# A change to a kernel

A Trainium2 kernel in raw Bass. Each change is traced through the code before it is run; then its result is given, and at the end why.

## The inputs

From the reference program:

~~~python
D_MODEL = 1024
BATCH = 1
SEQ = 256
DEPTH = 1
PLE_DIM = 256
D_FF = 2816
EPS = 1e-6
ATT_HEADS = 8
ATT_HEAD_DIM = 64
KV_LATENT = 128
IDX_HEADS = 8
IDX_HEAD_DIM = 64
TOPK_MAX = 256
Q_BLOCK = 128
ATT_SCALE = ATT_HEAD_DIM ** -0.5
IDX_W_SCALE = (IDX_HEADS ** -0.5) * (IDX_HEAD_DIM ** -0.5)
REL_BUCKETS = 32
REL_MAX_DIST = 128
HG_HEADS = 4
HG_KEY_DIM = 128
HG_VAL_DIM = 128
CHUNK = 64
ATT_WIDTH = ATT_HEADS * ATT_HEAD_DIM
IDX_Q_WIDTH = IDX_HEADS * IDX_HEAD_DIM
HG_KW = HG_HEADS * HG_KEY_DIM
HG_VW = HG_HEADS * HG_VAL_DIM
IN_SPLITS = (ATT_WIDTH, KV_LATENT, IDX_Q_WIDTH, IDX_HEAD_DIM, IDX_HEADS, HG_KW, HG_KW, HG_VW, HG_VW, D_MODEL, D_MODEL)
N_IN = sum(IN_SPLITS)
SSD_EXPAND = 2
SSD_INNER = SSD_EXPAND * D_MODEL
SSD_HEAD_DIM = 64
SSD_HEADS = SSD_INNER // SSD_HEAD_DIM
SSD_GROUPS = 4
SSD_HPG = SSD_HEADS // SSD_GROUPS
SSD_STATE = 128
SSD_CONV = 4
SSD_XBC = SSD_INNER + 2 * SSD_GROUPS * SSD_STATE
SCONV_DIM = D_MODEL
SCONV_K = 3
IN_DIM = sum(IN_SIZES)
def setup_inputs(seed=0):
    out = dict(first_inputs(seed))
    for name, value in second_inputs(seed + 1).items():
        if name != "x":
            out[name + "_2"] = value
    return out
def setup_inputs(seed=0):
    import zlib
    import numpy as np
    out = dict(_drawn_inputs(seed))
    spreads = {}
    factors = {'kv_norm_g': 3.156,
     'b_gate': 8.0,
     'ffn2_post_g': 3.496,
     'ple_pre_g': 4.611,
     'ssd_conv_b_2': 8.0,
     'd_skip_2': 3.402,
     'ssd_norm_w_2': 3.984,
     'norm_ffn_w_2': 2.725}
    for name, (base, spread) in spreads.items():
        noise = np.random.default_rng([zlib.crc32(name.encode()), seed]).standard_normal(out[name].shape)
        drawn = base * np.exp(spread * noise) if base else spread * noise
        out[name] = __import__('jax').numpy.asarray(drawn.astype(out[name].dtype))
    for name, factor in factors.items():
        out[name] = (out[name] * factor).astype(out[name].dtype)
    return out
~~~

## The kernel

This version passes the check below. Parts that the changes do not touch are left out, as marked.

~~~python
from contextlib import ExitStack
import math
import numpy as np
import concourse.bass as bass
from concourse import mybir
F32 = mybir.dt.float32
F32R = mybir.dt.float32r
U32 = mybir.dt.uint32
ALU = mybir.AluOpType
ACT = mybir.ActivationFunctionType
AX = mybir.AxisListType
P = 128
T = 256
NT = T // P
D = 1024
# ... lines 16 to 19 left out
HEADS, HEAD_DIM, LATENT = 8, 64, 128
# ... lines 21 to 34 left out
RING = 3
# ... lines 36 to 45 left out
BASE = {}
N_UNITS = 0
for _name, _n in PARTS:
    BASE[_name] = N_UNITS
# ... lines 50 to 63 left out
NREL = 384
# ... lines 65 to 67 left out
    at, out = 0, {}
# ... lines 69 to 72 left out
def in_series():
    out = {}
    def add(name, members):
        before = 0
# ... lines 77 to 79 left out
    turned = ["_n0", "_n1", "_m1", "_n2", "_n3", "_n4", "_m2", "_n5"]
# ... lines 81 to 97 left out
def build(nc, stream, small, consts, bgate, posts, xin, pin, out):
    ctx = ExitStack()
    with ctx:
        sems = {}
        series = SERIES
        def S(name):
            name = series.get(name, (name, 0))[0]
            if name not in sems:
                sems[name] = ctx.enter_context(nc.semaphore(name))
            return sems[name]
        def W(name, n):
            return S(name), n + series.get(name, (name, 0))[1]
# ... lines 110 to 117 left out
        post = sb("post", [P, D])
# ... lines 119 to 121 left out
        st = sb("st", [P, 64])
        half = sb("half", [P, 8])
        ps = ctx.enter_context(nc.psum_tensor("ps", [P, 8, 512], F32))
# ... lines 125 to 130 left out
        ident = C("ident")
# ... lines 132 to 134 left out
        def at(phase, name, shape, dt=F32, over=None):
            size = 4 * int(np.prod(shape[1:]))
            off = top.get(phase, 0) if over is None else over
            if over is None:
                top[phase] = off + size
                assert off + size <= room, (phase, name, off + size, room)
            t = nc.alloc_sbuf_tensor_at(f"{phase}_{name}", shape, dt, offset=base + off)
            return t
        def here(phase):
            return top.get(phase, 0)
        def scratch(phase):
            return at(phase, "hn", [P, NT, D])
        hn_f = scratch("f")
        sil = at("f", "sil", [P, NT, FCH])
        prod = at("f", "prod", [P, NT, FCH])
        hTh = at("f", "hTh", [P, 2, T], F32R)
        hTl = at("f", "hTl", [P, 2, T], F32R)
# ... lines 152 to 157 stand in the diff
        hn_m = scratch("m")
        qiT = at("m", "qiT", [P, PAIRS, T])
# ... lines 160 to 168 left out
        ybh = at("m", "ybh", [P, 4, T], F32R)
        ybl = at("m", "ybl", [P, 4, T], F32R)
        yah = at("m", "yah", [P, 4, T], F32R)
        yal = at("m", "yal", [P, 4, T], F32R)
        gates = at("m", "gates", [P, NT, D])
        gates_a = [vv, sgh]
# ... lines 175 to 190 left out
        lg = [nc.alloc_sbuf_tensor_at("m_lg0", [P, HEADS, P], F32, offset=base + qa_at),
              at("m", "lg1", [P, HEADS, T], over=r_at + 2 * 8192)]
        pT = at("m", "pT", [P, NT, HEADS, P], over=r_at + 3 * 8192)
        relu = [hn_m[:, 0, 0:384].rearrange("p (a b) -> p a b", a=3), hn_m[:, 0, 512:896].rearrange("p (a b) -> p a b", a=3)]
        hn_s = scratch("s")
# ... lines 196 to 215 left out
        rscr = nc.dram_tensor("rel_scratch", (HEADS, NREL), F32).ap()
# ... lines 217 to 220 left out
        def _(sp):
# ... lines 222 to 243 left out
            for t in range(NT):
                sp.wait_ge(*W("final_ready", t + 1))
                sp.dma_start(out[t * P:(t + 1) * P, :], hn_f[:, t, :]).then_inc(S("out_written"), 16)
            sp.wait_ge(*W("out_written", 16 * NT))
        @block.gpsimd
        def _(pool):
            count = [0]
            def link(ins):
                count[0] += 1
# ... lines 253 to 261 stand in the diff
                link(pool.tensor_scalar(st[:, a:b], st[:, a:b], f / width, f * EPS, ALU.mult, ALU.add))
                pool.tensor_tensor(st[:, a:b], st[:, a:b], half[:, 0:b - a], ALU.pow).then_inc(S(name), 1)
            def rstd(n, a, scale=1.0):
                for t in range(NT):
# ... lines 266 to 276 stand in the diff
            pool.tensor_tensor(st[:, 8:12], st[:, 8:12], half[:, 0:4], ALU.pow).then_inc(S("rstd_kv"), 1)
# ... lines 278 to 281 left out
            src = rscr[:, 0:T]
            src = bass.AP(tensor=src.tensor, offset=src.offset, ap=[[1, P], [NREL, HEADS], [1, T]])
            pool.dma_start(bias[:, :, :], src).then_inc(S("bias_loaded"), 16)
            for t in range(NT):
# ... lines 286 to 301 stand in the diff
            rstd("n6", 0)
        @block.tensor
        def _(pe):
            drained = {}
            def take(banks, by):
                for b in banks:
                    for name, n in drained.get(b, []):
                        pe.wait_ge(*W(name, n))
                    drained[b] = by
                return banks
            def begin(u, reg=None):
                pe.wait_ge(*W("lo_ready", u + 1))
            def three(o, a, b, start, stop, swap=False):
                (ah, al), (bh, bl) = a, b
                pe.matmul(o, ah, bh, start=start, stop=False)
                pe.matmul(o, ah, bl, start=False, stop=False)
                return pe.matmul(o, al, bh, start=False, stop=stop)
            def w(slot, a, b):
                return whi[slot][:, a:b], wlo[slot][:, a:b]
            def acts(hl, k, t=None):
                hi, lo = hl
                if t is None:
# ... lines 324 to 330 stand in the diff
                    if t and early:
                        ins.then_inc(S(early), 1)
                    if t and between:
# ... lines 334 to 339 stand in the diff
                    if n == nk - 1 and bias_row is not None:
# ... lines 341 to 350 stand in the diff
                s = u % RING
                for j in range(2):
                    for k in range(KD):
                        if ready and j == 0:
                            pe.wait_ge(*W(ready, k + 1))
                        c = k * 256 + j * P
                        ins = three(ps[:, bank, j * T:(j + 1) * T], w(s, c, c + P), acts(yT, k), k == 0, k == KD - 1)
                ins.then_inc(S("unit_used"), 1)
            def turn_pair(j, bank, ready, src, name):
                take([bank], [(f"ylo_{name}", 2 * (j + 1))])
                if ready:
                    pe.wait_ge(*W(*ready))
# ... lines 363 to 380 left out
            def turn_half(half_, banks, ready, src, name):
                turn_pair(2 * half_, banks[0], ready, src, name)
                turn_pair(2 * half_ + 1, banks[1], None, src, name)
            def ffn(f):
                u0 = BASE[f"ffn{f}"]
                name = NET_NORM[f]
                acc, gu, tr = [4, 5, 6, 7], [0, 1], 2
                TRN = S(f"tr_done{f}")
                def up(s, half_, banks, between=None):
                    for t in range(NT):
# ... lines 391 to 396 stand in the diff
                    return ins
                def turn_hidden():
                    for k in range(2):
                        for t in range(NT):
                            ins = pe.transpose(ps[:, tr, (k * NT + t) * P:(k * NT + t + 1) * P],
                                               prod[:, t, k * P:(k + 1) * P], ident)
                    ins.then_inc(TRN, 1)
                def down(s, first, between=None):
# ... lines 405 to 412 left out
                    ins.then_inc(S("unit_used"), 1)
                def last_down(s):
# ... lines 415 to 422 left out
                    ins.then_inc(S("unit_used"), 1)
# ... lines 424 to 426 left out
                def step(c, s0, first, between=None):
# ... lines 428 to 440 left out
                    down((s0 + 2) % RING, first, between)
                halves = {1: [("x_loaded0", 16), ("x_loaded1", 16)], 2: [("h_n2", 2), ("h_n2", 4)],
                          3: [("h_n5", 2), ("h_n5", 4)]}[f]
# ... lines 444 to 450 stand in the diff
                begin(u0 + 1)
                up((u0 + 1) % RING, 1, [4, 6])
                take(gu, [])
                take([tr], [])
                take(acc, [({1: "h_n1", 2: "h_n3", 3: "h_n6"}[f], {1: 2, 2: 4, 3: 2}[f])])
# ... lines 456 to 460 left out
                pe.wait_ge(*W("lo_ready", u0 + FFN_UNITS))
# ... lines 462 to 484 left out
            ins.then_inc(S("unit_used"), 1)
# ... lines 486 to 495 left out
            def level(n):
# ... lines 497 to 505 left out
                bs = take([4, 5], [("level_out", n + 1)])
# ... lines 507 to 532 left out
            banks = {("g_h", 0): ([2, 3], [("gh_out", 2)]), ("gate_b", 0): ([0, 1], [("gate_b_out", 2)]),
                     ("gate_b", 2): ([2, 3], [("gate_b_out", 4)]), ("gate_a", 0): ([6, 7], [("gate_a_out", 2)])}
            for n, (part, m) in enumerate(BETWEEN):
                level(n + 1)
                if m % 2 == 0:
                    bs = take(*banks[part, m])
# ... lines 539 to 553 left out
            def latent_queries(n):
                bs = take([4, 5], [("ql_out", 2 * (n + 1))])
# ... lines 556 to 564 left out
            bs = take([2, 3], [("gate_a_out", 4)])
# ... lines 566 to 568 left out
            for t in range(NT):
# ... lines 570 to 573 left out
                ins.then_inc(S("ybT_done"), 1)
            def logits(qt):
                nk = (qt + 1) * P
                for n in range(4):
                    b = take([4 + n], [("lg_out", 4 * qt + n + 1)])[0]
                    for r in range(2):
                        o, hd = ps[:, b, r * T:r * T + nk], 2 * n + r
                        pe.matmul(o, qlat[:, hd, qt * P:(qt + 1) * P], kvT[:, 0, 0:nk], start=True, stop=False)
                        ins = pe.matmul(o, C("flip"), bias[:, hd, T - nk:T], start=False, stop=True)
# ... lines 583 to 604 stand in the diff
                    for kt in range(qt + 1):
                        ins = pe.matmul(ps[:, b, :], ckvn[:, kt, :],
# ... lines 607 to 612 stand in the diff
                    a = HEAD_DIM * (hd % 2)
# ... lines 614 to 633 stand in the diff
                     {0: (1, [2, 3], ("ma_out", 8), hn_m, "m1")})
            ffn(2)
            u = BASE["ple_proj"]
            begin(u)
# ... lines 638 to 650 stand in the diff
            for part in ("s_c", "s_x", "s_b"):
# ... lines 652 to 654 left out
            for j in range(2):
                bs = take([2 * j, 2 * j + 1], [("gb_out", 2 * (j + 1))])
# ... lines 657 to 665 left out
            ins.then_inc(S("unit_used"), 1)
            for n in range(12):
# ... lines 668 to 676 left out
                elif n >= 4:
                    q, t = (n - 4) // 2, (n - 4) % 2
                    b = take([2 + n % 2], [("xdt_out", n - 3)])[0]
                    pe.wait_ge(*W("xs_ready", 4 * q + 4))
# ... lines 681 to 683 left out
            def sums_ahead(q):
                bs = take([4, 5], [("seg_sub", 8 * (q + 1)), ("cross_exp", 2 * (q + 1))])
# ... lines 686 to 701 left out
            def keys_by_queries(g, b):
                take([b], [("cb_out", 3 * (g + 1))])
# ... lines 704 to 714 stand in the diff
                    sums_ahead(q + 1)
# ... lines 716 to 731 left out
            bs = take([0, 1], [("ga_out", 2)])
# ... lines 733 to 751 left out
        def _(act):
            done = [0]
            count = [0]
            def link(ins):
                count[0] += 1
                ins.then_inc(S("act_chain"), 1)
                act.wait_ge(*W("act_chain", count[0]))
            def hi(u, slot):
                act.activation(whi[slot][:, :], raw[slot][:, :], ACT.Copy).then_inc(S("hi_ready"), 1)
            def through(part, n):
                act.wait_ge(*W("unit_used", BASE[part] + n))
            def ahead(n):
                while done[0] < min(n, N_UNITS):
                    u = done[0]
                    act.wait_ge(*W(f"raw_loaded{u % RING}", 16 * (u // RING + 1)))
                    if u >= RING:
                        act.wait_ge(*W("unit_used", u - RING + 1))
                    hi(u, u % RING)
                    done[0] += 1
            cur = [hn_f]
            def junk(t):
                return cur[0][:, t, :]
            def turned(n, g, banks, halves=(0, 1)):
                for f in range(4 * halves[0], 4 * halves[-1] + 4):
                    if f % 2 == 0:
                        act.wait_ge(*W(f"nT_{n}", f // 2 + 1))
                    src = ps[:, banks[f // 2], (f % 2) * T:(f % 2 + 1) * T]
                    sc = 1.0 if g is None else M(g)[:, f:f + 1]
                    act.activation(yTh[:, f, :], src, ACT.Copy, scale=sc).then_inc(S(f"yhi_{n}"), 1)
            def ffn(f):
                u0 = BASE[f"ffn{f}"]
# ... lines 783 to 819 left out
            def post_sums(part, units, n):
                for t in range(NT):
# ... lines 822 to 825 left out
                    act.activation(junk(t), ps[:, 4 + 2 * t:6 + 2 * t, :].rearrange("p a b -> p (a b)"), ACT.Square,
                                   accum_out=st[:, 2 + t:3 + t]).then_inc(S(f"ss_{n}"), 1)
# ... lines 828 to 844 left out
            act.activation(st[:, 40:48], st[:, 40:48], ACT.Exp).then_inc(S("lb_exp"), 1)
            act.activation(M("a_log"), M("a_log"), ACT.Exp).then_inc(S("alog_exp"), 1)
            def both(t):
                return t.rearrange("p a b -> p (a b)")
            def project(part, name, dst, fn, b):
                for m in range(2):
                    through(part, m + 1)
                    act.activation(both(dst[:, 2 * m:2 * m + 2, :]), ps[:, b + m, :], fn).then_inc(S(f"{name}_out"), 1)
# ... lines 853 to 857 left out
            for t in range(NT):
                through("kv", 1)
                act.activation(hn_m[:, t, 0:LATENT], ps[:, t, 0:LATENT], ACT.Square,
                               accum_out=st[:, 8 + t:9 + t]).then_inc(S("ss_kv"), 1)
                act.activation(hn_m[:, t, LATENT:LATENT + 64], ps[:, t, LATENT:LATENT + 64], ACT.Square,
                               accum_out=st[:, 10 + t:11 + t]).then_inc(S("ss_kv"), 1)
            act.wait_ge(*W("rel_done", 1))
            act.activation(rel8[:, :], ps[0:HEADS, 3, 0:NREL], ACT.Copy).then_inc(S("rel_ready"), 1)
# ... lines 866 to 869 left out
            act.activation(both(kvT[:, :, :]), ps[:, 2, :], ACT.Copy).then_inc(S("kvT_out"), 1)
# ... lines 871 to 878 left out
            for n in range(2):
                for hd in range(4 * n, 4 * n + 4):
                    act.wait_ge(*W("dots_done", hd + 1))
                    if hd >= 2:
                        act.wait_ge(*W("score_acc", 2 * (hd - 1)))
# ... lines 884 to 891 stand in the diff
                if n == 0:
                    through("i_h", 2)
                    for t in range(NT):
                        act.activation(vv[:, t, :], ps[:, t, :], ACT.Copy).then_inc(S("ih_out"), 1)
# ... lines 896 to 904 left out
            for t in range(NT):
                act.wait_ge(*W("hg_o", t + 1))
                act.activation(on[:, t, 512:1024], ps[:, t, :], ACT.Square).then_inc(S("osq_ready"), 1)
# ... lines 908 to 918 left out
            ahead(BASE["gate_a"] + 3 + RING)
            for t in range(NT):
                act.wait_ge(*W("ybT_done", t + 1))
                act.activation(ybh[:, :, t * P:(t + 1) * P], ps[:, 6 + t, :].rearrange("p (a b) -> p a b", a=4),
                               ACT.Copy, scale=M("hg_norm")).then_inc(S("ybh_ready"), 1)
# ... lines 924 to 953 stand in the diff
            turned("m1", None, (0, 1, 2, 3), (1,))
            ahead(BASE["w_out"] + 3 + RING)
            cur[0] = hn_f
            post_sums("w_out", 4, "p1")
            turned("n2", "g_ffn2", IN_NET)
            norm_sums("n2", (4, 4))
            ahead(BASE["w_out"] + 4 + RING)
            act.wait_ge(*W("p_loaded", 16))
            act.activation(pTh[:, :, :], praw[:, :, :], ACT.Copy).then_inc(S("pTh_ready"), 1)
# ... lines 963 to 970 left out
            for j in range(2):
                for t in range(NT):
# ... lines 973 to 975 left out
                    else:
                        through("ple_gate", 2 * (j + 1))
                    act.activation(pgate[:, t, j * 512:(j + 1) * 512], ps[:, 4 + 2 * t + j, :], ACT.Sigmoid,
                                   scale=st[:, t:t + 1]).then_inc(S("pg_out"), 1)
                if j == 0:
# ... lines 981 to 987 stand in the diff
            turned("n4", "g_mix2", (0, 1, 2, 3))
            ahead(BASE["ple_gate"] + 4 + RING)
            w3 = M("sconv_w")
            for n in range(4):
                through("s_c", n + 1)
                act.activation(both(cx[:, 2 * n:2 * n + 2, :]), ps[:, 4 + n, :], ACT.Copy).then_inc(S("s_c_out"), 1)
# ... lines 994 to 1016 left out
            def conv_silu(n):
                act.wait_ge(*W("conv_out", 2 * (n + 1)))
                dst = xs[:, 2 * n:2 * n + 2, :] if n < 8 else bc[:, 2 * n - 16:2 * n - 14, :]
                act.activation(both(dst), both(cvt[:, n % 2, :, :]), ACT.Silu).then_inc(S("xs_ready"), 2)
            for n in range(12):
                through("xbc", n + 1)
                if n >= 2:
                    act.wait_ge(*W("xs_ready", 2 * (n - 1)))
# ... lines 1025 to 1087 left out
        def _(dve):
            done = [0]
            count = [0]
            def link(ins):
                count[0] += 1
                ins.then_inc(S("dve_chain"), 1)
                dve.wait_ge(*W("dve_chain", count[0]))
# ... lines 1095 to 1097 left out
            def through(part, n):
                dve.wait_ge(*W("unit_used", BASE[part] + n))
            def ahead(n):
                while done[0] < min(n, N_UNITS):
                    u = done[0]
                    dve.wait_ge(*W("hi_ready", u + 1))
                    lo(u, u % RING)
                    done[0] += 1
# ... lines 1106 to 1110 left out
            def turned(n, g, banks, halves=(0, 1)):
                for f in range(4 * halves[0], 4 * halves[-1] + 4):
                    src = ps[:, banks[f // 2], (f % 2) * T:(f % 2 + 1) * T]
                    if f % 2 == 0:
                        dve.wait_ge(*W(f"yhi_{n}", f + 2))
                    if g is None:
                        ins = dve.tensor_tensor(yTl[:, f, :], src, f32(yTh[:, f, :]), ALU.subtract)
                    else:
                        ins = dve.scalar_tensor_tensor(yTl[:, f, :], src, M(g)[:, f:f + 1], f32(yTh[:, f, :]),
                                                       ALU.mult, ALU.subtract)
                    ins.then_inc(S(f"ylo_{n}"), 1)
            def ffn(f):
                u0 = BASE[f"ffn{f}"]
# ... lines 1124 to 1138 left out
                def step(c, splits):
                    hidden(c)
                    for n in range(RING):
                        if n == 1:
                            gated(2 * c)
                        if n < splits:
                            dve.wait_ge(*W("hi_ready", 3 * c + (u0 + 2 + n + 1)))
                            lo(None, (s0 + n) % RING)
                with dve.Fori(1, NCH - 1) as c:
                    step(c, RING)
# ... lines 1149 to 1169 stand in the diff
            IN_NET = (2, 3, 2, 3)
            ahead(1)
            dve.wait_ge(*W("gains_loaded", 16))
            turned("n0", "g_ffn1", IN_NET, (0,))
# ... lines 1174 to 1179 left out
            link(dve.tensor_tensor(st[:, 36:40], lbr[:, 0, :], lbr[:, 1, :], ALU.max))
            for r in range(2):
# ... lines 1182 to 1188 stand in the diff
            ahead(BASE["f_h"] + 3)
            dve.wait_ge(*W("lb_exp", 1))
            link(dve.tensor_tensor(st[:, 44:48], st[:, 40:44], st[:, 44:48], ALU.add))
            link(dve.reciprocal(st[:, 44:48], st[:, 44:48]))
            link(dve.tensor_tensor(st[:, 40:44], st[:, 40:44], st[:, 44:48], ALU.mult))
# ... lines 1194 to 1199 left out
            dve.tensor_scalar(kf[:, :, :], sg[:, :, :], -1.0, 1.0, ALU.mult, ALU.add).then_inc(S("kf_ready"), 1)
# ... lines 1201 to 1300 left out
            dve.wait_ge(*W("score_init", 3))
# ... lines 1302 to 1309 stand in the diff
                    decayed(n + 2)
# ... lines 1311 to 1318 left out
            for t in range(NT):
                dve.wait_ge(*W("osq_ready", t + 1))
                dve.tensor_reduce(st[:, 16 + 4 * t:20 + 4 * t], on[:, t, 512:1024].rearrange("p (a b) -> p a b", a=HG),
                                  AX.X, ALU.add).then_inc(S("ss_hg"), 1)
# ... lines 1323 to 1335 left out
            for t in range(NT):
                dve.wait_ge(*W("ybh_ready", t + 1))
                v = slice(t * P, (t + 1) * P)
                dve.scalar_tensor_tensor(ybl[:, :, v], ps[:, 6 + t, :].rearrange("p (a b) -> p a b", a=4),
                                         M("hg_norm"), f32(ybh[:, :, v]), ALU.mult, ALU.subtract)\
# ... lines 1341 to 1347 stand in the diff
                    dve.wait_ge(*W("lg_done", 4 * qt + n + 1))
                    src = ps[:, 4 + n, :].rearrange("p (a b) -> p a b", a=2)[:, :, 0:nk]
                    dve.tensor_tensor(lg[qt][:, 2 * n:2 * n + 2, 0:nk], src, sel, ALU.add).then_inc(S("lg_out"), 1)
# ... lines 1351 to 1399 stand in the diff
            dve.tensor_tensor(pTl[:, :, :], praw[:, :, :], f32(pTh[:, :, :]), ALU.subtract).then_inc(S("pT_split"), 1)
# ... lines 1401 to 1407 stand in the diff
            ahead(BASE["ple_gate"] + 2 + RING)
            through("ple_proj", 1)
            for j in range(2):
                for t in range(NT):
                    dve.wait_ge(*W("pg_out", 2 * j + t + 1))
# ... lines 1413 to 1422 stand in the diff
            w3 = M("sconv_w")
# ... lines 1424 to 1517 left out
            def keys_out(g):
                dve.wait_ge(*W("cb_done", g + 1))
                b = 3 if g else 6
                dve.tensor_tensor(cbm[:, g, 0, :], ps[:, b, 0:P], tri, ALU.mult).then_inc(S("cb_out"), 1)
                dve.tensor_copy(cbm[:, g, 1, :], ps[:, b, P:2 * P]).then_inc(S("cb_out"), 1)
                dve.tensor_tensor(cbm[:, g, 2, :], ps[:, b, 2 * P:3 * P], tri, ALU.mult).then_inc(S("cb_out"), 1)
# ... lines 1524 to 1528 left out
            def gated(n):
                dve.wait_ge(*W("zs_ready", n + 1))
# ... lines 1531 to 1537 stand in the diff
                    dve.wait_ge(*W("y_done", q))
# ... lines 1539 to 1544 left out
                                          ALU.subtract, ALU.min).then_inc(S("seg_sub"), 1)
# ... lines 1546 to 1551 stand in the diff
                dve.tensor_tensor(sv, sv, m, ALU.mult).then_inc(S("sc_ready"), 1)
                if q + 1 < GROUPS:
                    keys_out(q + 1)
# ... lines 1555 to 1557 left out
            gated(7)
# ... lines 1559 to 1565 stand in the diff
                for f in range(GT * g, GT * g + GT):
# ... lines 1567 to 1569 left out
            for g in range(GROUPS):
                v = xs[:, GT * g:GT * g + GT, :]
                r = ps[:, 6 + g // 2:7 + g // 2, (g % 2) * T:(g % 2 + 1) * T].to_broadcast([P, GT, T])
# ... lines 1573 to 1580 stand in the diff
                if j:
                    ahead(BASE["ssd_proj"] + 7 + RING)
                    turned("m2", None, (0, 1, 2, 3), (0,))
                for t in range(NT):
                    c = slice(j * 512, (j + 1) * 512)
# ... lines 1586 to 1608 left out
            for t in range(NT):
# ... lines 1610 to 1613 left out
                dve.tensor_tensor(h[:, t, :], h[:, t, :], acc(t), ALU.add).then_inc(S("h_n6"), 1)
            dve.wait_ge(*W("post_loaded", 80))
# ... lines 1616 to 1735 left out
~~~

## The check

Each version is built for the chip and then run in the instruction-level simulator with its race detector on. The run must end, and the outputs must be finite and agree with the reference within bounds. A version can fail by a data race, a semaphore race, a deadlock, NaN or inf, wrong values, a read of memory that it has not written, or a refusal by the build. The simulator fills memory that was never written with NaN and refuses most reads of bytes that still belong to an earlier tile.

## Change 1, to the kernel above

~~~diff
--- before.py
+++ after.py
@@ -152,6 +152,7 @@
         hTh_last = at("f", "hTh_last", [P, 2, T], F32R)
         hTl_last = at("f", "hTl_last", [P, 2, T], F32R)
         pgate = at("f", "pgate", [P, NT, D])
+        pg_squares = at("f", "pg_squares", [P, NT, D])
         praw = at("f", "praw", [P, 2, T])
         pTh = at("f", "pTh", [P, 2, T], F32R)
         pTl = at("f", "pTl", [P, 2, T], F32R)
@@ -253,9 +254,7 @@
                 ins.then_inc(S("pool_chain"), 1)
                 pool.wait_ge(*W("pool_chain", count[0]))
             link(pool.memset(half[:, :], -0.5))
-            def load_post(n, free):
-                if free is not None:
-                    pool.wait_ge(*W(free[0], free[1]))
+            def load_post(n):
                 pool.dma_start(post[:, :], posts[n:n + 1, :].to_broadcast([P, D])).then_inc(S("post_loaded"), 16)
             def root(name, a, b, width, scale=1.0):
                 f = scale ** -2
@@ -266,11 +265,11 @@
                     pool.wait_ge(*W(f"ss_{n}", t + 1))
                     root(f"rstd_{n}", a + t, a + t + 1, D, scale)
             rstd("n0", 0)
-            load_post(0, None)
+            load_post(0)
             pool.dma_start(bg[:, :], bgate).then_inc(S("bg_loaded"), 16)
             rstd("p0", 2, 0.5)
             rstd("n1", 0)
-            load_post(1, ("h_n1", 2))
+            load_post(1)
             pool.wait_ge(*W("ss_kv", 4))
             link(pool.tensor_scalar(st[:, 8:10], st[:, 8:10], 1.0 / LATENT, EPS, ALU.mult, ALU.add))
             link(pool.tensor_scalar(st[:, 10:12], st[:, 10:12], 1.0 / HEAD_DIM, EPS, ALU.mult, ALU.add))
@@ -286,16 +285,15 @@
                 pool.wait_ge(*W("ss_hg", t + 1))
                 root("rstd_hg", 16 + 4 * t, 20 + 4 * t, HGD)
             rstd("p1", 2)
-            pool.wait_ge(*W("h_n2", 4))
+            rstd("n2", 0)
+            load_post(2)
             pool.dma_start(praw[:, :, :], pin.rearrange("(k p) t -> p k t", p=P)).then_inc(S("p_loaded"), 16)
-            load_post(2, ("h_n2", 4))
-            rstd("n2", 0)
             rstd("p2", 2, 0.5)
-            load_post(3, ("h_n3", 4))
             rstd("n3", 0)
+            load_post(3)
             rstd("p3", 2)
-            load_post(4, ("h_n4", 2))
             rstd("n4", 0)
+            load_post(4)
             pool.wait_ge(*W("ss_ssd", 1))
             root("rstd_ssd", 24, 32, GT * P)
             rstd("n5", 0)
@@ -324,7 +322,7 @@
                     return hi[:, k, :], lo[:, k, :]
                 return hi[:, k, t * P:(t + 1) * P], lo[:, k, t * P:(t + 1) * P]
             yT = (yTh, yTl)
-            def row_unit(u0, n, nk, hl, banks, bias_row=None, early=None, between=None):
+            def row_unit(u0, n, nk, hl, banks, bias_row=None, early=None, between=None, ready=None):
                 begin(u0 + n)
                 s = (u0 + n) % RING
                 for t in range(NT):
@@ -334,6 +332,8 @@
                         between()
                     o = ps[:, banks[t], :]
                     for k in range(4):
+                        if ready and t == 0:
+                            pe.wait_ge(*W(ready, 4 * n + k + 1))
                         last = n == nk - 1 and k == 3
                         ins = three(o, acts(hl, 4 * n + k, t), w(s, k * 512, (k + 1) * 512),
                                     n == 0 and k == 0, last and bias_row is None)
@@ -341,10 +341,8 @@
                         ins = pe.matmul(o, ident[0:4, bias_row:bias_row + 1].to_broadcast([4, P]),
                                         bg[:, :], start=False, stop=True)
                 ins.then_inc(S("unit_used"), 1)
-            def rows(u0, nk, hl, banks, ready=None):
+            def rows(u0, nk, hl, banks):
                 for n in range(nk):
-                    if ready:
-                        pe.wait_ge(*W(ready, 4 * n + 4))
                     row_unit(u0, n, nk, hl, banks)
             def features(u, bank, ready=None):
                 begin(u)
@@ -391,6 +389,8 @@
                         if t and between:
                             between()
                         for k in range(4):
+                            if t == 0 and between:
+                                pe.wait_ge(*W(f"ylo_{name}", k + 1))
                             ins = three(ps[:, banks[t], :], acts(yT, 4 * half_ + k, t), w(s, k * 512, (k + 1) * 512),
                                         half_ == 0 and k == 0, half_ == 1 and k == 3)
                     ins.then_inc(S("unit_used"), 1)
@@ -444,7 +444,6 @@
                 if f < 3:
                     turn_half(0, [2, 3], halves[0], h, name)
                 take([4, 6], [])
-                pe.wait_ge(*W(f"ylo_{name}", 4))
                 begin(u0)
                 up(u0 % RING, 0, [4, 6], lambda: turn_half(1, [2, 3], halves[1], h, name))
                 pe.wait_ge(*W(f"ylo_{name}", KD))
@@ -583,22 +582,14 @@
                     ins.then_inc(S("lg_done"), 1)
             pe.wait_ge(*W("ql_out", 4))
             pe.wait_ge(*W("bias_loaded", 16))
-            for j in range(2):
-                logits(j)
-                if j == 0:
-                    pe.wait_ge(*W("yb_ready", 2))
-                bs = take([2 * j, 2 * j + 1], [("mb_out", 2 * (j + 1))])
-                rows(BASE["br_b"] + j, 1, (ybh, ybl), bs)
-            for qt in range(NT):
-                pe.wait_ge(*W("probs_ready", qt + 1))
-                for n in range(2 * (qt + 1)):
-                    kt, g = n // 2, n % 2
-                    m = 2 * qt + n
-                    b = take([4 + n % 2], [("pT_out", m + 1)])[0]
-                    for r in range(4):
-                        ins = pe.transpose(ps[:, b, r * P:(r + 1) * P], lg[qt][:, 4 * g + r, kt * P:(kt + 1) * P],
-                                           ident)
-                    ins.then_inc(S("pT_done"), 1)
+            def probabilities_turned(m, b):
+                qt = 0 if m < 2 else 1
+                kt, g = (m - 2 * qt) // 2, m % 2
+                take([b], [("pT_out", m + 1)])
+                for r in range(4):
+                    ins = pe.transpose(ps[:, b, r * P:(r + 1) * P], lg[qt][:, 4 * g + r, kt * P:(kt + 1) * P], ident)
+                ins.then_inc(S("pT_done"), 1)
+            def latents(qt):
                 pe.wait_ge(*W("pT_out", 2 + 4 * qt))
                 for g in range(2):
                     b = take([6 + g], [("ol_out", 2 * qt + g + 1)])[0]
@@ -607,6 +598,7 @@
                                         pT[:, kt, 4 * g:4 * g + 4, :].rearrange("p a b -> p (a b)"),
                                         start=(kt == 0), stop=(kt == qt))
                     ins.then_inc(S("ol_done"), 1)
+            def attended(qt):
                 b = take([4], [("ya_ready", qt + 1)])[0]
                 pe.wait_ge(*W("ol_out", 2 * (qt + 1)))
                 for hd in range(HEADS):
@@ -614,20 +606,47 @@
                     ins = pe.matmul(ps[a:a + 64, b, (hd // 2) * P:(hd // 2 + 1) * P],
                                     M("w_uv")[:, hd * 64:(hd + 1) * 64], olat[:, hd, :], start=True, stop=True)
                 ins.then_inc(S("oT_done"), 1)
+            def branch_a(j, t):
+                u = BASE["br_a"] + j
+                if t == 0:
+                    begin(u)
+                for k in range(4):
+                    ins = three(ps[:, 2 * j + t, :], acts((yah, yal), k, t), w(u % RING, k * 512, (k + 1) * 512),
+                                k == 0, k == 3)
+                ins.then_inc(S("unit_used") if t else S("br_a_t0"), 1)
+            logits(0)
+            pe.wait_ge(*W("yb_ready", 2))
+            rows(BASE["br_b"], 1, (ybh, ybl), take([0, 1], [("mb_out", 2)]))
+            logits(1)
+            pe.wait_ge(*W("probs_ready", 1))
+            probabilities_turned(0, 4)
+            probabilities_turned(1, 5)
+            row_unit(BASE["br_b"] + 1, 0, 1, (ybh, ybl), take([2, 3], [("mb_out", 4)]), between=lambda: latents(0))
+            attended(0)
+            take([0], [("ma_out", 6)])
+            take([2], [("ma_out", 8)])
+            pe.wait_ge(*W("ya_ready", 1))
+            for j in range(2):
+                branch_a(j, 0)
+            pe.wait_ge(*W("probs_ready", 2))
+            for m, b in zip(range(2, 6), (4, 5, 1, 3)):
+                probabilities_turned(m, b)
+            latents(1)
+            attended(1)
+            take([1], [("ma_out", 6)])
+            take([3], [("ma_out", 8)])
             pe.wait_ge(*W("ya_ready", 2))
             for j in range(2):
-                bs = take([2 * j, 2 * j + 1], [("ma_out", 4 * (j + 1))])
-                row_unit(BASE["br_a"] + j, 0, 1, (yah, yal), bs,
-                         between=(lambda: turn_half(0, [0, 1], ("ma_out", 4), hn_m, "m1")) if j else None)
+                branch_a(j, 1)
+            turn_half(0, [0, 1], ("ma_out", 6), hn_m, "m1")
             def out_proj(part, nk, hl, by, ready, early=None, turns={}):
                 for j in range(2):
                     for n in range(nk):
                         turn = turns.get(nk * j + n)
                         if n == 0:
                             bs = take([4 + j, 6 + j], [by[j]])
-                        if j == 0 or n == nk - 1:
-                            pe.wait_ge(*W(ready, 4 * n + 4))
                         row_unit(BASE[part] + nk * j, n, nk, hl, bs,
+                                 ready=ready if j == 0 else None,
                                  early=early if j == 1 and n == nk - 1 else None,
                                  between=(lambda: turn_half(*turn)) if turn else None)
             out_proj("w_out", 2, yT, [("h_n2", 4)] * 2, "ylo_m1", "t0_w_out",
@@ -638,13 +657,14 @@
             take([0, 1, 2, 3], [("pm_out", 4)])
             pe.wait_ge(*W("pT_split", 1))
             for t in range(NT):
+                if t:
+                    turn_half(0, [4, 6], ("h_n3", 2), h, "n3")
                 for j in range(2):
                     for k in range(2):
                         c = k * D + j * 512
                         ins = three(ps[:, 2 * t + j, :], acts((pTh, pTl), k, t), w(u % RING, c, c + 512),
                                     k == 0, k == 1)
             ins.then_inc(S("unit_used"), 1)
-            turn_half(0, [4, 6], ("h_n3", 2), h, "n3")
             out_proj("ple_gate", 2, yT, [("pg_out", 2), ("pg_out", 4)], "ylo_n3", "t0_ple_gate",
                      {0: (1, [5, 7], ("h_n3", 4), h, "n3")})
             turn_full(hn_s, "n4")
@@ -704,11 +724,12 @@
                 pe.matmul(ps[:, b, 0:T], bc[:, g, 0:P], bc[:, GROUPS + g, :], start=True, stop=True)
                 pe.matmul(ps[:, b, T:T + P], bc[:, g, P:T], bc[:, GROUPS + g, P:T],
                           start=True, stop=True).then_inc(S("cb_done"), 1)
-            pe.wait_ge(*W("xs_ready", 24))
-            keys_by_queries(0, 6)
             for q in range(8):
                 take([q % 3], [("zs_ready", q + 1)])
                 features(BASE["z"] + q, q % 3)
+                if q == 0:
+                    pe.wait_ge(*W("xs_ready", 24))
+                    keys_by_queries(0, 6)
                 if q + 1 < GROUPS:
                     keys_by_queries(q + 1, 3)
                 if q < 7:
@@ -884,8 +905,8 @@
                     act.activation(both(relu[hd % 2]), ps[:, 6 + hd % 2, 0:3 * P], ACT.Relu)\
                        .then_inc(S("relu_out"), 1)
                 if n == 0:
-                    ahead(BASE["i_h"] + n + 1 + RING)
                     exponential(2)
+            ahead(BASE["i_h"] + 1 + RING)
             for n, (part, m) in enumerate(BETWEEN):
                 if n + 3 <= len(LEVELS) + 1:
                     exponential(n + 3)
@@ -924,30 +945,42 @@
             act.wait_ge(*W("on_ready", 4))
             gate(1, "gate_a", gates_a[1], 2)
             ahead(BASE["gate_a"] + 4 + RING)
-            for qt in range(NT):
+            def exponentials(qt):
                 nk = (qt + 1) * P
                 act.wait_ge(*W("max_ready", qt + 1))
                 for hd in range(HEADS):
                     act.activation(lg[qt][:, hd, 0:nk], lg[qt][:, hd, 0:nk], ACT.Exp,
                                    bias=st[:, MAXIMA[qt] + hd:MAXIMA[qt] + hd + 1],
                                    accum_out=st[:, TOTALS[qt] + hd:TOTALS[qt] + hd + 1]).then_inc(S("exp_ready"), 1)
-                if qt == 0:
-                    ahead(BASE["br_b"] + 1 + RING)
-            for qt in range(NT):
-                for n in range(2 * (qt + 1)):
-                    kt, g = n // 2, n % 2
-                    act.wait_ge(*W("pT_done", 2 * qt + n + 1))
-                    act.activation(both(pT[:, kt, 4 * g:4 * g + 4, :]), ps[:, 4 + n % 2, :], ACT.Copy)\
-                       .then_inc(S("pT_out"), 1)
+            def probabilities_out(m, b):
+                kt, g = (m - (0 if m < 2 else 2)) // 2, m % 2
+                act.wait_ge(*W("pT_done", m + 1))
+                if m == 2:
+                    act.wait_ge(*W("ol_done", 2))
+                act.activation(both(pT[:, kt, 4 * g:4 * g + 4, :]), ps[:, b, :], ACT.Copy).then_inc(S("pT_out"), 1)
+            def latents_out(qt):
                 for g in range(2):
                     act.wait_ge(*W("ol_done", 2 * qt + g + 1))
+                    if qt:
+                        act.wait_ge(*W("oT_done", qt))
                     act.activation(both(olat[:, 4 * g:4 * g + 4, :]), ps[:, 6 + g, :], ACT.Copy)\
                        .then_inc(S("ol_out"), 1)
+            def attended_out(qt):
                 act.wait_ge(*W("oT_done", qt + 1))
                 act.activation(yah[:, :, qt * P:(qt + 1) * P], ps[:, 4, :].rearrange("p (a b) -> p a b", a=4),
                                ACT.Copy).then_inc(S("yah_ready"), 1)
-                if qt == 0:
-                    ahead(BASE["br_b"] + 2 + RING)
+            exponentials(0)
+            ahead(BASE["br_b"] + 1 + RING)
+            probabilities_out(0, 4)
+            probabilities_out(1, 5)
+            latents_out(0)
+            exponentials(1)
+            attended_out(0)
+            ahead(BASE["br_b"] + 2 + RING)
+            for m, b in zip(range(2, 6), (4, 5, 1, 3)):
+                probabilities_out(m, b)
+            latents_out(1)
+            attended_out(1)
             ahead(BASE["br_a"] + 1 + RING)
             turned("m1", None, (0, 1, 2, 3), (0,))
             ahead(BASE["br_a"] + 2 + RING)
@@ -981,7 +1014,7 @@
                     ahead(BASE["ple_gate"] + 3 + RING)
             for t in range(NT):
                 act.wait_ge(*W("pm_out", 3 + t))
-                act.activation(junk(t), pgate[:, t, :], ACT.Square, accum_out=st[:, 2 + t:3 + t])\
+                act.activation(pg_squares[:, t, :], pgate[:, t, :], ACT.Square, accum_out=st[:, 2 + t:3 + t])\
                    .then_inc(S("ss_p3"), 1)
             cur[0] = hn_s
             norm_sums("n4", (1, 2))
@@ -1149,21 +1182,29 @@
                 step(NCH - 1, min(2, N_UNITS - (u0 + FFN_UNITS - 1)))
                 done[0] = u0 + FFN_UNITS + 1
                 hidden(NCH, hTh_last, hTl_last)
-            def post_norm(n, new, src, gain_loaded, by_halves):
-                dve.wait_ge(*W("post_loaded", gain_loaded))
+            def times_gain(src, j):
+                c = slice(j * 512, (j + 1) * 512)
+                for t in range(NT):
+                    dve.tensor_tensor(scr[0][:, t, c], src(t)[:, c], post[:, c], ALU.mult).then_inc(S("dve_chain"), 1)
+                    count[0] += 1
+            def post_norm(n, new, src, by_halves, first=0):
                 def renew(t, c):
                     dve.wait_ge(*W(f"rstd_{n}", t + 1))
                     dve.scalar_tensor_tensor(h[:, t, c], scr[0][:, t, c], st[:, 2 + t:3 + t], h[:, t, c],
                                              ALU.mult, ALU.add).then_inc(S(f"h_{new}"), 1)
                 for t in range(NT):
                     dve.wait_ge(*W(f"ss_{n}", t + 1))
-                    link(dve.tensor_tensor(scr[0][:, t, :], src(t), post[:, :], ALU.mult))
-                    if not by_halves:
+                    if first < D:
+                        link(dve.tensor_tensor(scr[0][:, t, first:], src(t)[:, first:], post[:, first:], ALU.mult))
+                    else:
+                        dve.wait_ge(*W("dve_chain", count[0]))
+                    if by_halves:
+                        renew(t, slice(0, 512))
+                    else:
                         renew(t, slice(0, D))
                 if by_halves:
-                    for j in range(2):
-                        for t in range(NT):
-                            renew(t, slice(j * 512, (j + 1) * 512))
+                    for t in range(NT):
+                        renew(t, slice(512, D))
             def acc(t):
                 return ps[:, 4 + 2 * t:6 + 2 * t, :].rearrange("p a b -> p (a b)")
             scr = [hn_f]
@@ -1182,7 +1223,8 @@
                 dve.tensor_tensor(st[:, 40 + 4 * r:44 + 4 * r], lbr[:, r, :], st[:, 36:40], ALU.subtract)\
                    .then_inc(S("lb_sub"), 1)
             ahead(BASE["f_h"] + 2)
-            post_norm("p0", "n1", acc, 16, False)
+            dve.wait_ge(*W("post_loaded", 16))
+            post_norm("p0", "n1", acc, False)
             scr[0] = hn_m
             normed("n1", hn_m)
             turned("n1", "g_mix", (0, 1, 2, 3))
@@ -1302,8 +1344,7 @@
             for n in range(2):
                 for hd in range(4 * n, 4 * n + 4):
                     scores(hd)
-                if n == 0:
-                    ahead(BASE["i_h"] + n + 1 + RING)
+            ahead(BASE["i_h"] + 1 + RING)
             dve.wait_ge(*W("score_acc", 2 * HEADS))
             for n, (part, m) in enumerate(BETWEEN):
                 if n + 2 <= len(LEVELS) + 1:
@@ -1341,7 +1382,7 @@
                    .then_inc(S("yb_ready"), 1)
             best(1, 3)
             chosen(1)
-            for qt in range(NT):
+            def selected(qt):
                 nk = (qt + 1) * P
                 sel = rivals(qt).rearrange("p (a b) -> p a b", a=1).to_broadcast([P, 2, nk])
                 for n in range(HEADS // 2):
@@ -1351,49 +1392,66 @@
                 dve.wait_ge(*W("lg_out", 4 * (qt + 1)))
                 dve.tensor_reduce(st[:, MAXIMA[qt]:MAXIMA[qt] + 8], lg[qt][:, :, 0:nk], AX.X, ALU.max, negate=True)\
                    .then_inc(S("max_ready"), 1)
-                if qt == 0:
-                    ahead(BASE["gate_a"] + 4 + RING)
-                for t in range(NT):
-                    through("br_b", qt + 1)
-                    c = slice(qt * 512, (qt + 1) * 512)
-                    if qt == 0 and t == 0:
-                        dve.wait_ge(*W("gate_b_out", 4))
-                        dve.wait_ge(*W("ybT_done", 2))
-                    dve.tensor_tensor(hn_m[:, t, c], ps[:, 2 * qt + t, :], gates[:, t, c], ALU.mult)\
-                       .then_inc(S("mb_out"), 1)
+            def probabilities(qt):
+                nk = (qt + 1) * P
                 dve.wait_ge(*W("exp_ready", 8 * (qt + 1)))
                 total = st[:, TOTALS[qt]:TOTALS[qt] + 8]
                 link(dve.reciprocal(total, total))
                 r = total.rearrange("p (a b) -> p a b", b=1).to_broadcast([P, HEADS, nk])
                 dve.tensor_tensor(lg[qt][:, :, 0:nk], lg[qt][:, :, 0:nk], r, ALU.mult).then_inc(S("probs_ready"), 1)
-                if qt == 0:
-                    ahead(BASE["br_b"] + 1 + RING)
-            for qt in range(NT):
+            def branch_b_out(j):
+                through("br_b", j + 1)
+                for t in range(NT):
+                    c = slice(j * 512, (j + 1) * 512)
+                    if j == 0 and t == 0:
+                        dve.wait_ge(*W("gate_b_out", 4))
+                        dve.wait_ge(*W("ybT_done", 2))
+                    dve.tensor_tensor(hn_m[:, t, c], ps[:, 2 * j + t, :], gates[:, t, c], ALU.mult)\
+                       .then_inc(S("mb_out"), 1)
+            def attended_low(qt):
                 dve.wait_ge(*W("yah_ready", qt + 1))
                 q = slice(qt * P, (qt + 1) * P)
                 dve.tensor_tensor(yal[:, :, q], ps[:, 4, :].rearrange("p (a b) -> p a b", a=4), f32(yah[:, :, q]),
                                   ALU.subtract).then_inc(S("ya_ready"), 1)
-                if qt == 0:
-                    ahead(BASE["br_b"] + 2 + RING)
+            def branch_a_out(j, t, n):
+                if t == 0:
+                    dve.wait_ge(*W("br_a_t0", j + 1))
+                else:
+                    through("br_a", j + 1)
+                dve.wait_ge(*W("gate_a_out", 4))
+                c = slice(j * 512, (j + 1) * 512)
+                dve.tensor_tensor(gates_a[j][:, t, :], ps[:, 2 * j + t, :], gates_a[j][:, t, :], ALU.mult)\
+                   .then_inc(S("ma_out"), 1)
+                dve.wait_ge(*W("ma_out", 2 * n + 1))
+                dve.tensor_tensor(hn_m[:, t, c], hn_m[:, t, c], gates_a[j][:, t, :], ALU.add)\
+                   .then_inc(S("ma_out"), 1)
+            selected(0)
+            ahead(BASE["gate_a"] + 4 + RING)
+            probabilities(0)
+            branch_b_out(0)
+            selected(1)
+            ahead(BASE["br_b"] + 1 + RING)
+            branch_b_out(1)
+            attended_low(0)
+            probabilities(1)
+            ahead(BASE["br_b"] + 2 + RING)
+            branch_a_out(0, 0, 0)
+            branch_a_out(1, 0, 1)
+            attended_low(1)
+            branch_a_out(0, 1, 2)
+            turned("m1", None, (0, 1, 2, 3), (0,))
+            branch_a_out(1, 1, 3)
             ahead(BASE["br_a"] + 1 + RING)
-            for j in range(2):
-                if j:
-                    turned("m1", None, (0, 1, 2, 3), (0,))
-                for t in range(NT):
-                    through("br_a", j + 1)
-                    dve.wait_ge(*W("gate_a_out", 4))
-                    c = slice(j * 512, (j + 1) * 512)
-                    n = 2 * (2 * j + t)
-                    dve.tensor_tensor(gates_a[j][:, t, :], ps[:, 2 * j + t, :], gates_a[j][:, t, :], ALU.mult)\
-                       .then_inc(S("ma_out"), 1)
-                    dve.wait_ge(*W("ma_out", n + 1))
-                    dve.tensor_tensor(hn_m[:, t, c], hn_m[:, t, c], gates_a[j][:, t, :], ALU.add)\
-                       .then_inc(S("ma_out"), 1)
-                ahead(BASE["br_a"] + j + 1 + RING)
+            ahead(BASE["br_a"] + 2 + RING)
             turned("m1", None, (0, 1, 2, 3), (1,))
+            ahead(BASE["w_out"] + 2 + RING)
+            scr[0] = hn_f
+            dve.wait_ge(*W("post_loaded", 32))
+            dve.wait_ge(*W("nT_m1", 4))
+            through("w_out", 2)
+            times_gain(acc, 0)
             ahead(BASE["w_out"] + 3 + RING)
-            scr[0] = hn_f
-            post_norm("p1", "n2", acc, 32, True)
+            post_norm("p1", "n2", acc, True, 512)
             turned("n2", "g_ffn2", IN_NET)
             ahead(BASE["w_out"] + 4 + RING)
             dve.wait_ge(*W("pTh_ready", 1))
@@ -1401,7 +1459,8 @@
             dve.wait_ge(*W("rstd_n2", NT))
             ffn(2)
             ahead(BASE["ple_proj"] + 2)
-            post_norm("p2", "n3", acc, 48, True)
+            dve.wait_ge(*W("post_loaded", 48))
+            post_norm("p2", "n3", acc, True)
             turned("n3", "g_ple", (4, 6, 5, 7), (0,))
             ahead(BASE["ple_proj"] + 3)
             turned("n3", "g_ple", (4, 6, 5, 7), (1,))
@@ -1413,10 +1472,14 @@
                     c = slice(j * 512, (j + 1) * 512)
                     dve.tensor_tensor(pgate[:, t, c], pgate[:, t, c], ps[:, 2 * t + j, :], ALU.mult)\
                        .then_inc(S("pm_out"), 1)
+                    dve.wait_ge(*W("post_loaded", 64))
+                    dve.wait_ge(*W("ss_n3", NT))
+                    dve.wait_ge(*W("pm_out", 2 * j + t + 1))
+                    link(dve.tensor_tensor(hn_s[:, t, c], pgate[:, t, c], post[:, c], ALU.mult))
                 if j == 0:
                     ahead(BASE["ple_gate"] + 3 + RING)
-            dve.wait_ge(*W("pm_out", 4))
-            post_norm("p3", "n4", lambda t: pgate[:, t, :], 64, False)
+            scr[0] = hn_s
+            post_norm("p3", "n4", None, False, D)
             normed("n4", hn_s)
             turned("n4", "g_mix2", (0, 1, 2, 3))
             ahead(BASE["ple_gate"] + 4 + RING)
@@ -1531,7 +1594,6 @@
                 dve.wait_ge(*W("y_out", 2 * n + 2))
                 v = xs[:, 2 * n:2 * n + 2, :]
                 dve.tensor_tensor(v, v, zs[:, :, :], ALU.mult).then_inc(S("z_out"), 1)
-            keys_out(0)
             for q in range(8):
                 dve.wait_ge(*W("bc_done", q + 1))
                 if q:
@@ -1546,6 +1608,8 @@
                 if q:
                     y_out(dve, S, xs, ps, ds, q - 1)
                     gated(q - 1)
+                else:
+                    keys_out(0)
                 dve.wait_ge(*W("seg_exp", 2 * (q + 1)))
                 m = cbm[:, q // 2:q // 2 + 1, :, :].rearrange("p a b c -> p a (b c)").to_broadcast([P, 4, 3 * P])
                 sv = seg[:, :, :, :].rearrange("p a b c -> p a (b c)")
@@ -1559,7 +1623,7 @@
             ahead(BASE["z"] + 8 + RING)
             dve.wait_ge(*W("ssg_done", GROUPS))
             dve.tensor_copy(st[:, 24:32], ps[:, 3, 0:8]).then_inc(S("ss_ssd"), 1)
-            ahead(BASE["g_a"] + 2 + RING)
+            ahead(BASE["g_a"] + 1 + RING)
             dve.wait_ge(*W("rb_done", 1))
             nw = M("ssd_norm")
             def low_halves(g):
@@ -1573,8 +1637,7 @@
                 dve.tensor_tensor(v, v, r, ALU.mult).then_inc(S("yn_out"), 1)
                 if g:
                     low_halves(g - 1)
-                if g == 2:
-                    ahead(BASE["g_a"] + 3 + RING)
+                    ahead(BASE["g_a"] + g + 1 + RING)
             low_halves(GROUPS - 1)
             ahead(BASE["ssd_proj"] + 4 + RING)
             for j in range(2):
~~~

### Trace

1. The diff in order.
   - `pg_squares` [P,NT,D] is added to phase f, after `pgate`; `praw`, `pTh` and `pTl` move up 8 KiB.
   - Pool: `load_post` loses its explicit wait and loads 2, 3 and 4 each move behind an `rstd`; the `praw` load moves behind `rstd("n2", 0)`.
   - PE `row_unit` takes `ready` and waits per k; `rows` loses its wait. Net `up` waits `ylo` k+1 in its first half.
   - PE attention tail is reordered: banks 0 to 7, semaphores `pT_done`, `ol_done`, `oT_done`, new `br_a_t0`. Then `out_proj`, the `n3` turn, and `keys_by_queries(0, 6)` move.
   - ACT: `exponentials`, `probabilities_out`, `latents_out` and `attended_out` are reordered; the p3 squares go to `pg_squares`.
   - DVE: `times_gain` is new, `post_norm` takes `first`, the attention tail is reordered, p3 products go to `hn_s`, and `keys_out(0)` and the `g_a` lookahead move.

2. Does `load_post(1)` overwrite `post` while DVE reads it? It follows `rstd("n1", 0)`, which waits `ss_n1` at 1 and 2. Those sums belong to the renewed `h`, and the p0 products of `post` are linked before the `h_n1` increments. The body of `norm_sums` is left out; nothing printed contradicts its wait on `h_n1`. The loads for n2, n3 and n4 follow the same pattern, and the totals 16, 32, 48, 64, 80 match the DVE waits.

3. New space: with FCH 256, phase f holds hn 8 KiB, sil 2, prod 2, four hT 8, `pgate` 8, `pg_squares` 8 and the p tensors 6, about 42 KiB. Phase m holds more than that in `hn_m`, `qiT`, the y tensors, `gates` and its remaining buffers. The growth is small against it.

4. Per-k waits: `out_proj("w_out", 2, ...)` with j=0, n=0 waits `ylo_m1` at 1,2,3,4 and n=1 waits 5,6,7,8. DVE raises it by one per feature tile. With j=1 there is no wait, but PE has already passed 8. In the net, `up` half 0 waits 1 to 4, and the second half follows the wait for KD. The turn between the two t trips needs only `ylo` 2 and 4 for banks 2 and 3. This closes.

5. Attention tail, transposes: m=0,1 use banks 4,5; m=2..5 use 4,5,1,3. ACT uses the same list. `pT` slot (kt 0, g 0) is rewritten at m=2, and `act.wait_ge(*W("ol_done", 2))` closes that reuse. `olat` is rewritten for qt=1 behind `oT_done` 1. Bank 4 at m=2 was last used by `attended(0)`, and `take` waits `ya_ready` 1. Banks 1 and 3 last held branch b, and `take` waits `mb_out` 2 and 4.

6. Branch a: t=0 writes banks 0 and 2 and increments `br_a_t0` to 1, 2; t=1 increments `unit_used`. On DVE the `ma_out` totals are n=0: 1,2; n=1: 3,4; n=2: 5,6; n=3: 7,8. `("ma_out", 6)` therefore means that columns 0 to 511 of `hn_m` are final for both t, and bank 0's last read came at 1. The first m1 half turn can start there while `branch_a_out(1, 1, 3)` follows `turned` on DVE. That last branch does not feed the first turn, so no cycle appears.

7. p3: DVE writes `hn_s[:, t, c]`, the same offset 0 as `hn_f`. Could ACT still write squares there? The n3 sums are closed by `ss_n3` at NT, and the p3 squares now target `pg_squares`. The product reads `pgate` behind `pm_out` 2j+t+1, and `post` behind 64. The renewal waits for `dve_chain`. This place was separated with care.

8. `keys_out(0)` now sits in q=0 before `seg_exp`; PE issues `keys_by_queries(0, 6)` after `features` at q=0, in bank 6. `keys_by_queries(1, 3)` follows it. The score work needing `cbm` comes after `keys_out(0)`. No printed line makes `bc_done` 1 depend on `cb_out`; the surrounding lines are partly left out.

9. p1: DVE now runs
   `scr[0] = hn_f`, `dve.wait_ge(*W("post_loaded", 32))`, `dve.wait_ge(*W("nT_m1", 4))`, `through("w_out", 2)`, `times_gain(acc, 0)`.
   For t=0 it writes `hn_f[:, 0, 0:512]` from bank 4; for t=1 it writes `hn_f[:, 1, 0:512]` from bank 6. PE has finished those banks after two `w_out` units, since nk=2 and j=0 uses banks 4 and 6. `nT_m1` 4 also closes PE's reads of `hn_m`, which shares offset 0.

10. Who else writes `hn_f` in that window? ACT executes `cur[0] = hn_f` and `post_sums("w_out", 4, "p1")`. Its instruction is `act.activation(junk(t), ps[:, 4 + 2 * t:6 + 2 * t, :]..., ACT.Square, accum_out=...)`, with `junk(t)` equal to `cur[0][:, t, :]`. It writes all 1024 columns of `hn_f[:, t, :]`, including 0 to 511, where `times_gain` places its products.

11. Is there an order between the two writes? Formerly the product followed `dve.wait_ge(*W(f"ss_{n}", t + 1))`, so the squares were finished. In `times_gain` no `ss_p1` wait stands. In the other direction, `times_gain` increments only `dve_chain`, DVE's own chain. ACT waits on PE progress around `w_out`; PE's remaining two units need `lo_ready`, which DVE supplied in `ahead(BASE["w_out"] + 2 + RING)` before `times_gain`. None of those paths contains the new writes. Four lines of `post_sums` are left out, but the diff leaves them alone, and no semaphore distinct to the new product is raised for them to meet.

12. What if the products merely happen to finish first? ACT then replaces the first 512 columns by squares. `post_norm("p1", "n2", acc, True, 512)` waits `ss_p1` and forms only `src(t)[:, 512:]` again, then `renew(t, slice(0, 512))` reads the squares as products. Every such run would add wrong values to `h`. The p3 separation of step 7 has no counterpart here.

13. There is a second conflict in the same place: `times_gain` reads banks 4 and 6 on DVE while ACT's Square reads banks 4 to 7 on the same partitions. The Trainium skill's PSUM page says that reads by ScalarE and VectorE on one bank and quadrant at once also collide. Nothing printed orders these two reads either.

14. Weighing: the unordered pair on `hn_f[:, t, 0:512]` exists on every schedule and is met while `w_out` ends, before any output is compared. The corrupted products come second, as wrong values only if no detector stops the run. The remaining reordered places close on the printed waits. The forecast is a data race between DVE's early products and ACT's square scratch.

Verdict before the run: it fails with a data race (chance of passing: 4 in 100).

### Result

The version failed with a data race.

~~~text
PsumBankConflict: PSUM bank conflict (core 0): Activation READ(ps) and the earlier DVE READ(ps) both use PSUM bank 4, partitions 0-31, and nothing orders them: the earlier instruction is DVE instruction #288 and engine Activation is only synchronized with DVE instructions through #286.
Prior Instruction I-7085 : DVE TensorTensor wait:S[unit_used]>=60 out=[dt.float32@f_hn_49_set:[[2048, 128], [1, 512]]] in=[dt.float32@ps_set+2048:[[4096, 128], [1, 512]], dt.float32@post_set:[[1024, 128], [1, 512]]] op=AluOpType.mult  update:S[dve_chain]++1
Current Instruction I-5933 : ACT Activation wait:S[t0s]>=2 out=[dt.float32@f_hn_49_set:[[2048, 128], [1, 1024]], dt.float32@st_set+2:[[64, 128], [1, 1]]] in=[dt.float32@ps_set+2048:[[4096, 128], [1, 1024]], 0, 1, 0] func=ActivationFunctionType.Square  update:S[sss]++1
~~~

## Trying a fix

Steps 9 to 13 found it: DVE #288 is the t=0 product of `times_gain` on bank 4, and Activation's Square, waiting only `t0s` 2, knows DVE through #286. A repair that keeps the early products must order both reads and keep the squares out of `hn_f`, whose products must survive.

~~~diff
--- before.py
+++ after.py
@@ -987,6 +987,8 @@
             turned("m1", None, (0, 1, 2, 3), (1,))
             ahead(BASE["w_out"] + 3 + RING)
+            cur[0] = pg_squares
+            act.wait_ge(*W("gained_p1", NT))
+            post_sums("w_out", 4, "p1")
             cur[0] = hn_f
-            post_sums("w_out", 4, "p1")
             turned("n2", "g_ffn2", IN_NET)
             norm_sums("n2", (4, 4))
@@ -1186,6 +1188,5 @@
                 c = slice(j * 512, (j + 1) * 512)
                 for t in range(NT):
-                    dve.tensor_tensor(scr[0][:, t, c], src(t)[:, c], post[:, c], ALU.mult).then_inc(S("dve_chain"), 1)
-                    count[0] += 1
+                    dve.tensor_tensor(scr[0][:, t, c], src(t)[:, c], post[:, c], ALU.mult).then_inc(S("gained_p1"), 1)
             def post_norm(n, new, src, by_halves, first=0):
                 def renew(t, c):
~~~

ACT reads banks 4 to 7 only after both early products, and its squares go to `pg_squares`, idle until p3. The renewals reach those products through `ss_p1` and `rstd_p1`. No cycle appears: the products need only two `w_out` units, whose weights ACT has prepared before its new wait. The risks are one more semaphore, phase m bytes under `pg_squares`, likely dead by then, and a later fault in p3 or the `keys_out` move that this one hid. Chance of passing: 77 in 100.

The patched version failed with a data race.

~~~text
RaceCondition: Single-core race (core 0)
READ(s_cbm_98) without proper synchronization with prior op WRITE(s_cbm_98) which is DVE instruction #585, but this READ is only synchronized with DVE instructions through #584.
Prior Instruction I-7618 : DVE TensorTensor wait:S[cb_done]>=1 out=[dt.float32@s_cbm_98_set:[[1536, 128], [1, 128]]] in=[dt.float32@ps_set+3072:[[4096, 128], [1, 128]], dt.float32@cn_set+128:[[2304, 128], [1, 128]]] op=AluOpType.mult  update:S[cb_out]++1
Current Instruction I-7622 : DVE TensorTensor wait:S[seg_exp]>=2 out=[dt.float32@s_seg_103_set:[[1536, 128], [1, 1536]]] in=[dt.float32@s_seg_103_set:[[1536, 128], [1, 1536]], dt.float32@s_cbm_98_set:[[1536, 128], [0, 4], [1, 384]]] op=AluOpType.mult  update:S[sc_ready]++1
~~~

### A second try, on top of the first

The bank 4 fault is gone; this one it hid. DVE #585, the first `keys_out(0)` product, writes `cbm` columns 0 to 127 of group 0; the score product at q=0 reads all 384. The change moved `keys_out(0)` from before the loop to directly before that product, so only `dve.wait_ge(*W("seg_exp", 2))` stands between them, and it carries DVE only through #584. Queue order does not make the writes visible. A repair must supply the completion of all three writes, each of which raises `cb_out`: a wait for 3, since `keys_out(1)` adds its own only after the product. The calls for groups 1, 2 and 3 come at q=0, 1 and 2 but are read first at q=2, 4 and 6, behind later waits; step 8 considered only the order of issue.

~~~diff
--- before.py
+++ after.py
@@ -1612,4 +1612,5 @@
                 else:
                     keys_out(0)
+                    dve.wait_ge(*W("cb_out", 3))
                 dve.wait_ge(*W("seg_exp", 2 * (q + 1)))
                 m = cbm[:, q // 2:q // 2 + 1, :, :].rearrange("p a b c -> p a (b c)").to_broadcast([P, 4, 3 * P])
~~~

`cb_out` reaches 3 exactly when the three writes of group 0 have landed, and DVE has already issued them, so the wait adds no cycle and closes the read of all 384 columns. No count changes. The call keeps its moved place. What may still show is a fault behind this point: the `g_a` lookahead now reaches one unit further at g=3, and its unit order is left out, so a deadlock there is possible though unlikely. Chance of passing: 80 in 100.

The patched version passed the check.

The run confirms that both reported pairs are ordered and that nothing later in the kernel fails the check; the patched version was not run on a chip. The patch cures both faults and keeps the early products. ACT's single wait for NT also holds its t=0 squares behind the t=1 product, which is more order than that slice needs. The choice of `pg_squares` rested in part on left-out phase m tensors, and no run shows the new scratch without the new wait, or the wait without the scratch.

## Why change 1 failed

The deciding rule is the Trainium skill's PSUM page: ScalarE and VectorE may not use one bank and quadrant at once, reads included. Before the change the `ss_p1` wait stood in front of each product and protected both the bank and the scratch.

A chip is exposed: overlapping reads give error 1004 and mostly wrong data. If they do not overlap, ACT, released during the last `w_out` unit, likely squares over the products that `renew` reads (not run).

For `cbm` the rule is on the skill's VectorE page: the pipeline flush between two Vector instructions does not make a read after a write safe; a semaphore wait does. Before the change `keys_out(0)` preceded the q=0 `seg_sub` work, so the wait for `seg_exp`, raised after that work, likely covered its writes too. Moved behind that work, they lost this cover.

The trace in hindsight. Steps 10, 11 and 13 decided the first fault. Step 13 names the reported pair; step 14 ranked the `hn_f` writes first, while the message reports the bank reads.

One false statement, step 14: "The remaining reordered places close on the printed waits". The second run refuted it: the moved `keys_out(0)` had no wait for `cb_out` at 3 before the multiply, and the patched version adds it. Step 8 rested on program order and left-out lines.

Step 2 rested on the unprinted `norm_sums`, step 3 on the unprinted FCH. The first result settles step 11's doubt about the left-out `post_sums` lines: they hold no wait covering the product.

To carry over. When work on one engine is moved ahead of a wait that followed another engine's pass over the same PSUM bank and scratch buffer, check both for an order in the new direction; for the bank, though not for the scratch buffer, this includes reads against reads. When a same-engine producer is moved nearer its consumer, check that a wait still covers its completion.
